# A change to a kernel

A Trainium2 kernel in Tile for eight cores. Each change is traced through the code before it is run; then its result is given, and at the end why.

## The inputs

From the reference program:

~~~python
D_MODEL = 1024
BATCH = 1
SEQ = 1024
DEPTH = 2
N_POOL_LAYERS = DEPTH // 2
N_ATTN_LAYERS = DEPTH - N_POOL_LAYERS
POOL_WINDOWS = (2, 4, 8, 16)
N_POOL_GROUPS = len(POOL_WINDOWS)
POOL_GROUP_WIDTH = D_MODEL // N_POOL_GROUPS
HEAD_DIM = 64
N_HEADS = D_MODEL // HEAD_DIM
Q_BLOCK = 128
ATTN_SCALE = HEAD_DIM ** -0.5
NEG_BIG = -1e30
N_GROUPS = 4
EXPERTS_PER_GROUP = 4
N_EXPERTS = N_GROUPS * EXPERTS_PER_GROUP
TOP_K = 2
D_EXPERT = D_MODEL // 4
EPS = 1e-6
kernel_name = "yoco_pool_fox_hmoe_trunk"
_drawn_inputs = setup_float32
def setup_float32(seed: int = 0) -> dict:
    key = jax.random.key(0)
    ks = jax.random.split(key, 21)
    f32 = jnp.float32
    D = D_MODEL
    HD_ALL = N_HEADS * HEAD_DIM
    GW = POOL_GROUP_WIDTH
    def nrm(k, shape, fan_in):
        return jax.random.normal(k, shape, f32) * fan_in ** -0.5
    def gain(k, shape):
        return 1.0 + 0.02 * jax.random.normal(k, shape, f32)
    return {
        "x": jax.random.normal(ks[0], (BATCH, SEQ, D), f32),
        "mix_norm": gain(ks[1], (DEPTH, D)),
        "ffn_norm": gain(ks[2], (DEPTH, D)),
        "pool_w": nrm(ks[3], (N_POOL_LAYERS, N_POOL_GROUPS, GW, GW), GW),
        "pool_scale": 0.5 + 0.05 * jax.random.normal(ks[4], (N_POOL_LAYERS, D), f32),
        "kv_norm": gain(ks[5], (D,)),
        "w_k": nrm(ks[6], (D, HD_ALL), D),
        "w_v": nrm(ks[7], (D, HD_ALL), D),
        "w_f": nrm(ks[8], (D, N_HEADS), D),
        "b_f": 2.0 + 0.5 * jax.random.normal(ks[9], (N_HEADS,), f32),
        "w_q": nrm(ks[10], (N_ATTN_LAYERS, D, HD_ALL), D),
        "w_o": nrm(ks[11], (N_ATTN_LAYERS, HD_ALL, D), HD_ALL),
        "router_g": nrm(ks[12], (DEPTH, D, N_GROUPS), D),
        "router_g_b": 0.01 * jax.random.normal(ks[13], (DEPTH, N_GROUPS), f32),
        "router_e": nrm(ks[14], (DEPTH, D, N_EXPERTS), D),
        "router_e_b": 0.01 * jax.random.normal(ks[15], (DEPTH, N_EXPERTS), f32),
        "w_gate": nrm(ks[16], (DEPTH, N_EXPERTS, D, D_EXPERT), D),
        "w_up": nrm(ks[17], (DEPTH, N_EXPERTS, D, D_EXPERT), D),
        "w_down": nrm(ks[18], (DEPTH, N_EXPERTS, D_EXPERT, D), D_EXPERT),
        "final_norm": gain(ks[19], (D,)),
    }
def setup_float32(seed=0):
    import zlib
    import numpy as np
    out = dict(_drawn_inputs(seed))
    spreads = {}
    factors = {'kv_norm': 3.462, 'router_g_b': 4.47, 'router_e_b': 3.584, 'final_norm': 2.836}
    for name, (base, spread) in spreads.items():
        noise = np.random.default_rng([zlib.crc32(name.encode()), seed]).standard_normal(out[name].shape)
        drawn = base * np.exp(spread * noise) if base else spread * noise
        out[name] = __import__('jax').numpy.asarray(drawn.astype(out[name].dtype))
    for name, factor in factors.items():
        out[name] = (out[name] * factor).astype(out[name].dtype)
    return out
def setup_inputs():
    return {k: jnp.asarray(v).astype(jnp.bfloat16) for k, v in setup_float32(0).items()}
~~~

## The kernel

This version passes the check below. Lines that stand in the diff are not repeated here, as marked.

~~~python
import numpy as np
import ml_dtypes
from concourse import mybir
import concourse.bass as bass
BF = mybir.dt.bfloat16
F32 = mybir.dt.float32
A = mybir.AluOpType
ACTF = mybir.ActivationFunctionType
AX = mybir.AxisListType
G = [list(range(8))]
EPS = 1e-6
# ... lines 12 to 23 stand in the diff
    tri_strict = (p[:, None] < p[None, :]).astype(np.float32)
    tri_incl = (p[:, None] <= p[None, :]).astype(np.float32)
    mask_qk = np.where(p[None, :] > p[:, None], NEG, 0.0)
# ... lines 27 to 34 stand in the diff
        for g, w in enumerate((2, 4, 8, 16)):
            for t in range(128):
                gt = c * 128 + t
                cnt = min(gt + 1, w)
                for s in range(gt - cnt + 1, gt + 1):
                    if s >= c * 128:
                        band[c, s - c * 128, g, t] += 1.0 / cnt
                    else:
                        bandh[c, s - (c * 128 - 16), g, t] += 1.0 / cnt
                band[c, t, g, t] -= 1.0
    return cb, cf, band.reshape(8 * 128, 512), bandh.reshape(8 * 16, 512)
def kernel(tc, ins, outs):
    nc = tc.nc
    bf = ml_dtypes.bfloat16
    cb_np, cf_np, band_np, bandh_np = _consts()
    cb_d = nc.inline_tensor(cb_np.astype(bf), name="cb_tab")
    cf_d = nc.inline_tensor(cf_np.astype(np.float32), name="cf_tab")
    band_d = nc.inline_tensor(band_np.astype(bf), name="band_tab")
    bandh_d = nc.inline_tensor(bandh_np.astype(bf), name="bandh_tab")
    pid = nc.sync.partition_id()
    with tc.sbuf_pool(name="cst", bufs=1) as cst, tc.sbuf_pool(name="wk", bufs=1) as wk, \
            tc.sbuf_pool(name="wp", bufs=2) as wp, \
            tc.psum_pool(name="psb", bufs=2) as psb, tc.psum_pool(name="psm", bufs=4) as psm:
        def sb(shape, dt, name, tag=None):
            return wk.tile(shape, dt, name=name, tag=tag or name)
        def mid(dt=F32, shape=None):
            return psm.tile(shape or ([128, 512] if dt == F32 else [128, 1024]), dt, name="mid", tag="mid")
        def big():
            return psb.tile([128, 1024], F32, name="big", tag="big")
        xs = sb([128, 1024], BF, "xs")
        xh = sb([16, 1024], BF, "xh")
        xrows = ins["x"].rearrange("b s d -> (b s) d")
        nc.sync.dma_start(out=xs[:], in_=xrows[bass.ds(pid * 128, 128), :])
        hst = nc.sync.snap(((pid + 7) % 8) * 128 + 112)
        nc.sync.dma_start(out=xh[:], in_=xrows[bass.ds(hst, 16), :])
        bnd = cst.tile([128, 4, 128], BF, name="bnd")
# ... lines 71 to 123 stand in the diff
        kin = sb([128, 8, 128], BF, "kin")
        qin = sb([128, 8, 128], BF, "qin")
        vin = sb([128, 8, 128], BF, "vin")
        lin = sb([128, 8, 2], F32, "lin")
# ... lines 128 to 146 stand in the diff
        gps = mid(BF)
# ... lines 148 to 159 stand in the diff
        def a2a(o, i, pat="R p S f -> S p R f", repeat=False, sizes=None):
            s = cc.sems[nsem[0]]
            nsem[0] += 1
# ... lines 163 to 215 stand in the diff
            nc.vector.tensor_scalar(out=pen[:], in0=lg[:, 0:4], scalar1=gmax[:], scalar2=NEG, op0=A.is_lt, op1=A.mult)
            em = sb([128, 16], F32, "em")
            nc.vector.tensor_tensor(out=em[:].rearrange("p (a b) -> p a b", a=4), in0=lg[:, 4:20].rearrange("p (a b) -> p a b", a=4),
                                    in1=pen[:].unsqueeze(2).broadcast_to([128, 4, 4]), op=A.add)
            top = sb([128, 8], F32, "top")
            nc.vector.max(out=top[:], in_=em[:])
            sel = sb([128, 16], BF, "sel")
            nc.vector.tensor_scalar(out=sel[:], in0=em[:], scalar1=top[:, 1:2], scalar2=None, op0=A.is_ge)
            pps = mid()
            nc.tensor.matmul(pps[:, 0:16], lhsT=tri_s, rhs=sel[:], start=True, stop=True)
            posx = sb([128, 16], F32, "posx")
            nc.vector.scalar_tensor_tensor(out=posx[:], in0=pps[:, 0:16], scalar=1.0, in1=sel[:], op0=A.add, op1=A.mult)
            posr = posx[:].rearrange("p (r j) -> p r j", j=2)
            P = sb([128, 2, 2, 8, 16], BF, "P")
            for j in range(2):
                nc.vector.tensor_tensor(out=P[:, j], in0=iota, in1=posr[:, :, j].unsqueeze(1).unsqueeze(3).broadcast_to([128, 2, 8, 16]), op=A.is_equal)
            ngm = sb([128, 1], F32, "ngm")
            nc.gpsimd.tensor_scalar(out=ngm[:], in0=gmax[:], scalar1=-1.0, scalar2=None, op0=A.mult)
            gex = sb([128, 4], F32, "gex")
            gsum = sb([128, 1], F32, "gsum")
            nc.scalar.activation(gex[:], lg[:, 0:4], ACTF.Exp, bias=ngm[:], accum_out=gsum[:])
            nv0 = sb([128, 1], F32, "nv0")
            nc.gpsimd.tensor_scalar(out=nv0[:], in0=top[:, 0:1], scalar1=-1.0, scalar2=None, op0=A.mult)
            eex = sb([128, 16], F32, "eex")
            nc.scalar.activation(eex[:], em[:], ACTF.Exp, bias=nv0[:])
            gat = sb([128, 16], F32, "gat")
            esum = sb([128, 1], F32, "esum")
            nc.vector.tensor_tensor_reduce(out=gat[:], in0=eex[:], in1=sel[:], scale=1.0, scalar=0.0, op0=A.mult, op1=A.add, accum_out=esum[:])
            den = sb([128, 1], F32, "den")
            nc.vector.tensor_tensor(out=den[:], in0=esum[:], in1=gsum[:], op=A.mult)
            nc.vector.reciprocal(den[:], den[:])
            nc.vector.tensor_scalar(out=gat[:], in0=gat[:], scalar1=den[:], scalar2=None, op0=A.mult)
            for j in range(2):
                xsrc = sb([128, 8, 8, CAP], BF, f"xsrc{j}")
                for kp in range(4):
                    xp = mid()
                    for kk in range(2):
                        k = 2 * kp + kk
                        nc.tensor.matmul(xp[:, kk * 256:kk * 256 + 256], lhsT=hn[:, k * 128:(k + 1) * 128],
                                         rhs=P[:, j].rearrange("p a b c -> p (a b c)"), start=True, stop=True)
                    for kk in range(2):
                        k = 2 * kp + kk
                        src = xp[:, kk * 256:kk * 256 + 256].rearrange("p (s r q) -> p s r q", s=2, r=8)
                        dst = xsrc[:, :, k, :].rearrange("p r (s q) -> p s r q", s=2)
                        if kk == 0:
                            nc.scalar.activation(dst, src, ACTF.Copy, scale=gc[:, 2 + l, k:k + 1])
                        else:
                            nc.vector.tensor_scalar(out=dst, in0=src, scalar1=gc[:, 2 + l, k:k + 1], scalar2=None, op0=A.mult)
                a2a(xin[l][j][:].rearrange("p r k s -> p r (k s)"), xsrc[:].rearrange("p r k s -> p r (k s)"))
            gps2 = mid(BF)
            gr_ = gat[:].rearrange("p (r j) -> p r j", j=2)
            for j in range(2):
                Pg = sb([128, 2, 8, 16], BF, f"Pg{j}")
                nc.gpsimd.tensor_tensor(out=Pg[:], in0=P[:, j], in1=gr_[:, :, j].unsqueeze(1).unsqueeze(3).broadcast_to([128, 2, 8, 16]), op=A.mult)
                for s in range(2):
                    nc.tensor.transpose(gps2[:, (2 * j + s) * 128:(2 * j + s + 1) * 128], Pg[:, s].rearrange("p r q -> p (r q)"), ident)
            GT = sb([128, 4, 128], BF, "GT")
            nc.vector.tensor_copy(GT[:].rearrange("p a b -> p (a b)"), gps2[:, 0:512])
            for j in range(2):
                wg, wu, wd = experts[j]
                x_ = xin[l][j]
                hh = sb([128, 2, 2, 8, 16], BF, f"hh{j}")
                for f in range(2):
                    gp = mid()
                    up = mid()
                    for k in range(8):
                        nc.tensor.matmul(gp[:, 0:256], lhsT=wg[:, k, f * 128:(f + 1) * 128], rhs=x_[:, :, k, :], start=k == 0, stop=k == 7)
                    for k in range(8):
                        nc.tensor.matmul(up[:, 0:256], lhsT=wu[:, k, f * 128:(f + 1) * 128], rhs=x_[:, :, k, :], start=k == 0, stop=k == 7)
                    sil = wp.tile([128, 256], F32, name="sil", tag="sil")
                    nc.scalar.activation(sil[:], gp[:, 0:256], ACTF.Silu)
                    v4 = lambda t: t.rearrange("p (r s q) -> p r s q", r=8, s=2)
                    nc.vector.tensor_tensor(out=hh[:, f].rearrange("p s r q -> p r s q"), in0=v4(up[:, 0:256]), in1=v4(sil[:]), op=A.mult)
                ysrc = sb([128, 2, 1024], BF, "ysrc", f"xsrc{j}")
                for s in range(2):
                    yp = big()
                    for f in range(2):
                        lh = hh[:, f, s].rearrange("p r q -> p (r q)")
                        for n in range(2):
                            nc.tensor.matmul(yp[:, 512 * n:512 * n + 512], lhsT=lh, rhs=wd[:, f, 512 * n:512 * n + 512], start=f == 0, stop=f == 1)
                    nc.scalar.activation(ysrc[:, s, 0:512], yp[:, 0:512], ACTF.Copy)
                    nc.vector.tensor_copy(ysrc[:, s, 512:1024], yp[:, 512:1024])
                a2a(yin[l][j][:].rearrange("p s d -> p (s d)"), ysrc[:].rearrange("p s d -> p (s d)"), pat="R (S a) d -> S (R a) d", sizes={"a": 16})
            cp = big()
            for j in range(2):
                for s in range(2):
                    for n in range(2):
                        nc.tensor.matmul(cp[:, 512 * n:512 * n + 512], lhsT=GT[:, 2 * j + s], rhs=yin[l][j][:, s, 512 * n:512 * n + 512],
                                         start=(j == 0 and s == 0), stop=(j == 1 and s == 1))
# ... lines 305 to 313 stand in the diff
            nc.vector.tensor_tensor(out=dst[:], in0=tp[:].rearrange("p (a b) -> p a b", a=8),
                                    in1=gc[:, vec, :].unsqueeze(2).broadcast_to([128, 8, 128]), op=A.mult)
        fps = mid()
        nc.tensor.matmul(fps[:, 0:16], lhsT=onesb[0:1, :], rhs=fbias[:], start=True, stop=False)
        for k in range(8):
            nc.tensor.matmul(fps[:, 0:16], lhsT=hTk[:, k], rhs=wf[:, k], start=False, stop=k == 7)
        z = sb([128, 16], F32, "z")
        nc.vector.tensor_copy(z[:], fps[:, 0:16])
        za = sb([128, 16], F32, "za")
        nc.scalar.activation(za[:], z[:], ACTF.Abs)
        nc.scalar.activation(za[:], za[:], ACTF.Exp, scale=-1.0)
        nc.scalar.activation(za[:], za[:], ACTF.Ln, bias=1.0)
        lf = sb([128, 8, 2], F32, "lf")
        zr = z[:].rearrange("p (s e) -> p s e", e=2)
        zar = za[:].rearrange("p (s e) -> p s e", e=2)
        for e in range(2):
            nc.vector.scalar_tensor_tensor(out=lf[:, :, 1 - e], in0=zr[:, :, e], scalar=0.0, in1=zar[:, :, e], op0=A.min, op1=A.subtract)
        a2a(lin[:], lf[:])
        def projT(wt, src, dst, scale):
            for hf in range(2):
                pp = mid()
                for s in range(4):
                    for k in range(8):
                        nc.tensor.matmul(pp[:, s * 128:(s + 1) * 128], lhsT=wt[:, k, (4 * hf + s) * 128:(4 * hf + s + 1) * 128], rhs=src[:, k], start=k == 0, stop=k == 7)
                nc.scalar.activation(dst[:, 4 * hf:4 * hf + 4].rearrange("p a b -> p (a b)"), pp[:], ACTF.Copy, scale=scale)
        ksrc = sb([128, 8, 128], BF, "ksrc")
        projT(wkk, hTk, ksrc, 1.0)
        a2a(kin[:], ksrc[:])
        qsrc = sb([128, 8, 128], BF, "qsrc")
        projT(wqq, hTq, qsrc, 0.125)
        a2a(qin[:], qsrc[:])
        vsrc = sb([128, 8, 128], BF, "vsrc")
        vp = big()
        for n in range(2):
            for k in range(8):
                nc.tensor.matmul(vp[:, 512 * n:512 * n + 512], lhsT=hTk[:, k], rhs=wvv[:, k, 512 * n:512 * n + 512], start=k == 0, stop=k == 7)
# ... lines 350 to 359 stand in the diff
        nc.gpsimd.memset(fq[:], 0.0)
# ... lines 361 to 449 stand in the diff
        invf = rms_inv(h, "fin")
        fo = sb([128, 1024], BF, "fo", "hn")
        nc.vector.scalar_tensor_tensor(out=fo[:], in0=h[:], scalar=invf[:], in1=fgb[:], op0=A.mult, op1=A.mult)
        a2a(fin[:], fo[:], pat="R p f -> S p R f", repeat=True)
        cctx.__exit__(None, None, None)
        nc.sync.dma_start(out=outs[0][0].rearrange("(r p) d -> p r d", p=128), in_=fin[:])
~~~

## The check

Each version is built for the chip and then run in the instruction-level simulator with its race detector on. The run must end, and the outputs must be finite and agree with the reference within bounds. A version can fail by a data race, a semaphore race, a deadlock, NaN or inf, wrong values, a read of memory that it has not written, or a refusal by the build. The simulator fills memory that was never written with NaN and refuses most reads of bytes that still belong to an earlier tile. Tile gives a tile its slot at its first write; tiles of one tag take their slots in the order in which the code first writes them, while other ready work may be reordered; a deadlock over slots is found when the kernel is built.

## Change 1, to the kernel above

~~~diff
--- before.py
+++ after.py
@@ -12,12 +12,7 @@
 CAP = 32
 NEG = -1e30
 def input_shard_spec():
-    e = ("core_a", "core_b", "hbm")
-    return {
-        "w_gate": (None, e, None, None),
-        "w_up": (None, e, None, None),
-        "w_down": (None, e, None, None),
-    }
+    return {}
 def _consts():
     p = np.arange(128)
     ident = np.eye(128)
@@ -27,8 +22,11 @@
     mask_kq = np.where(p[:, None] > p[None, :], NEG, 0.0)
     iota = np.zeros((128, 2, 8, 16), np.float32)
     iota[:] = (np.arange(2)[:, None, None] * 16 + np.arange(16)[None, None, :]) + 1.0
-    cb = np.concatenate([ident, tri_strict, mask_qk, mask_kq, np.ones((128, 128))], axis=1)
-    cf = np.concatenate([tri_incl, np.ones((128, 128)), iota.reshape(128, 256)], axis=1)
+    blk = np.zeros((128, 2, 128))
+    blk[64:, 0] = 1.0
+    blk[:64, 1] = 1.0
+    cb = np.concatenate([ident, tri_strict, mask_qk, mask_kq, np.ones((128, 128)), blk.reshape(128, 256)], axis=1)
+    cf = np.concatenate([tri_incl, np.ones((128, 128)), iota.reshape(128, 256), ident], axis=1)
     band = np.zeros((8, 128, 4, 128), np.float32)
     bandh = np.zeros((8, 16, 4, 128), np.float32)
     for c in range(8):
@@ -71,53 +69,57 @@
         bndh = cst.tile([16, 4, 128], BF, name="bndh")
         nc.sync.dma_start(out=bnd[:], in_=band_d[bass.ds(pid * 128, 128), :].rearrange("p (g t) -> p g t", g=4))
         nc.sync.dma_start(out=bndh[:], in_=bandh_d[bass.ds(pid * 16, 16), :].rearrange("p (g t) -> p g t", g=4))
-        cb = cst.tile([128, 5, 128], BF, name="cb")
-        nc.scalar.dma_start(out=cb[:], in_=cb_d[:, :].rearrange("p (a b) -> p a b", a=5))
-        cf = cst.tile([128, 512], F32, name="cf")
-        nc.scalar.dma_start(out=cf[:], in_=cf_d[:, :])
-        ident, tri_s, mqk, mkq, onesb = (cb[:, i] for i in range(5))
-        tri_f, ones_f = cf[:, 0:128], cf[:, 128:256]
-        iota = cf[:, 256:512].rearrange("p (s r q) -> p s r q", s=2, r=8)
-        pw = cst.tile([128, 4, 2, 256], BF, name="pw")
-        nc.scalar.dma_start(out=pw[:], in_=ins["pool_w"][0].rearrange("g (k p) d -> p g k d", p=128))
-        psc = cst.tile([128, 1024], BF, name="psc")
-        nc.scalar.dma_start(out=psc[:], in_=ins["pool_scale"][0:1, :].broadcast_to([128, 1024]))
-        fgb = cst.tile([128, 1024], BF, name="fgb")
+        cb = cst.tile([128, 7, 128], BF, name="cb")
         gr = cst.tile([40, 128], BF, name="gr")
         nc.scalar.dma_start(out=gr[0:16, :], in_=ins["mix_norm"].rearrange("l (k p) -> (l k) p", p=128))
         nc.scalar.dma_start(out=gr[16:32, :], in_=ins["ffn_norm"].rearrange("l (k p) -> (l k) p", p=128))
         nc.scalar.dma_start(out=gr[32:40, :], in_=ins["kv_norm"].rearrange("(k p) -> k p", p=128))
+        nc.scalar.dma_start(out=cb[:], in_=cb_d[:, :].rearrange("p (a b) -> p a b", a=7))
+        ident, tri_s, mqk, mkq, onesb = (cb[:, i] for i in range(5))
+        pw = cst.tile([128, 4, 2, 256], BF, name="pw")
+        nc.sync.dma_start(out=pw[:], in_=ins["pool_w"][0].rearrange("g (k p) d -> p g k d", p=128))
+        psc = cst.tile([128, 1024], BF, name="psc", tag="psc")
+        nc.sync.dma_start(out=psc[:], in_=ins["pool_scale"][0:1, :].broadcast_to([128, 1024]))
+        cf = cst.tile([128, 640], F32, name="cf")
+        nc.sync.dma_start(out=cf[:], in_=cf_d[:, :])
+        tri_f, ones_f, ident_f = cf[:, 0:128], cf[:, 128:256], cf[:, 512:640]
+        iota = cf[:, 256:512].rearrange("p (s r q) -> p s r q", s=2, r=8)
         rw = cst.tile([128, 2, 8, 20], BF, name="rw")
-        rbias = cst.tile([1, 2, 20], BF, name="rbias")
-        for l in range(2):
-            nc.scalar.dma_start(out=rw[:, l, :, 0:4], in_=ins["router_g"][l].rearrange("(k p) e -> p k e", p=128))
-            nc.scalar.dma_start(out=rw[:, l, :, 4:20], in_=ins["router_e"][l].rearrange("(k p) e -> p k e", p=128))
-            nc.scalar.dma_start(out=rbias[:, l, 0:4], in_=ins["router_g_b"][l:l + 1, :])
-            nc.scalar.dma_start(out=rbias[:, l, 4:20], in_=ins["router_e_b"][l:l + 1, :])
-        wf = cst.tile([128, 8, 16], BF, name="wf")
-        nc.scalar.dma_start(out=wf[:], in_=ins["w_f"].rearrange("(k p) e -> p k e", p=128))
-        fbias = cst.tile([1, 16], BF, name="fbias")
-        nc.scalar.dma_start(out=fbias[:], in_=ins["b_f"].rearrange("(o e) -> o e", o=1))
+        rbias = cst.tile([128, 2, 20], BF, name="rbias")
+        def load_router(l):
+            nc.sync.dma_start(out=rw[:, l, :, 0:4], in_=ins["router_g"][l].rearrange("(k p) e -> p k e", p=128))
+            nc.sync.dma_start(out=rw[:, l, :, 4:20], in_=ins["router_e"][l].rearrange("(k p) e -> p k e", p=128))
+            nc.sync.dma_start(out=rbias[:, l, 0:4], in_=ins["router_g_b"][l:l + 1, :].broadcast_to([128, 4]))
+            nc.sync.dma_start(out=rbias[:, l, 4:20], in_=ins["router_e_b"][l:l + 1, :].broadcast_to([128, 16]))
+        load_router(0)
         def load_experts(l):
             t = {}
             for j in range(2):
                 g = wk.tile([128, 8, 256], BF, name="eg", tag=f"eg{j}")
                 u = wk.tile([128, 8, 256], BF, name="eu", tag=f"eu{j}")
                 d = wk.tile([128, 2, 1024], BF, name="ed", tag=f"ed{j}")
-                nc.sync.dma_start(out=g[:], in_=ins["w_gate"][l, j].rearrange("(k p) f -> p k f", p=128))
-                nc.sync.dma_start(out=u[:], in_=ins["w_up"][l, j].rearrange("(k p) f -> p k f", p=128))
-                nc.sync.dma_start(out=d[:], in_=ins["w_down"][l, j].rearrange("(k p) f -> p k f", p=128))
+                eid = bass.ds(eids[j], 1)
+                nc.sync.dma_start(out=g[:], in_=ins["w_gate"][l, eid].rearrange("e (k p) f -> p (e k) f", p=128))
+                nc.sync.dma_start(out=u[:], in_=ins["w_up"][l, eid].rearrange("e (k p) f -> p (e k) f", p=128))
+                nc.sync.dma_start(out=d[:], in_=ins["w_down"][l, eid].rearrange("e (k p) f -> p (e k) f", p=128))
                 t[j] = (g, u, d)
             return t
+        eids = [nc.sync.snap(pid * 2), nc.sync.snap(pid * 2 + 1)]
         def load_sq(ap, tag):
             t = wk.tile([128, 8, 1024], BF, name="sq", tag=tag)
             for c in range(4):
                 nc.sync.dma_start(out=t[:, 2 * c:2 * c + 2], in_=ap[256 * c:256 * c + 256].rearrange("(k p) f -> p k f", p=128))
             return t
         experts0 = load_experts(0)
+        wf = cst.tile([128, 8, 16], BF, name="wf")
+        nc.sync.dma_start(out=wf[:], in_=ins["w_f"].rearrange("(k p) e -> p k e", p=128))
+        fbias = cst.tile([1, 16], BF, name="fbias")
+        nc.sync.dma_start(out=fbias[:], in_=ins["b_f"].rearrange("(o e) -> o e", o=1))
         wkk = load_sq(ins["w_k"], "sqk")
         wqq = load_sq(ins["w_q"][0], "sqq")
         wvv = load_sq(ins["w_v"], "sqv")
+        load_router(1)
+        fgb = cst.tile([128, 1024], BF, name="fgb", tag="psc")
         nc.sync.dma_start(out=fgb[:], in_=ins["final_norm"].rearrange("(o e) -> o e", o=1).broadcast_to([128, 1024]))
         xin = [[sb([128, 8, 8, CAP], BF, f"xin{l}{j}") for j in range(2)] for l in range(2)]
         yin = [[sb([128, 2, 1024], BF, f"yin{l}{j}") for j in range(2)] for l in range(2)]
@@ -128,19 +130,21 @@
         oin = sb([128, 8, 128], BF, "oin")
         fin = sb([128, 8, 1024], BF, "fin")
         shared = [t[:] for l in range(2) for t in xin[l] + yin[l]] + [kin[:], qin[:], vin[:], lin[:], oin[:], fin[:]]
-        sumsq_junk = sb([128, 1024], BF, "junk")
-        eps_t = cst.tile([128, 1], F32, name="eps_t")
-        nc.vector.memset(eps_t[:], EPS)
+        wz = cst.tile([128, 512], BF, name="wz")
+        nc.vector.memset(wz[:], 0.0)
+        wps = mid()
+        for _ in range(14):
+            nc.tensor.matmul(wps[:], lhsT=wz[:, 0:128], rhs=wz[:], start=True, stop=True)
         mhalf = cst.tile([128, 1], F32, name="mhalf")
         nc.gpsimd.memset(mhalf[:], -0.5)
         def rms_inv(src, name, parts=128):
             ss = sb([parts, 2], F32, name + "ss")
-            nc.scalar.activation(sumsq_junk[0:parts, 0:512], src[:, 0:512], ACTF.Square, accum_out=ss[:, 0:1])
+            sumsq_junk = sb([128, 1024], BF, "junk")
+            nc.scalar.activation(sumsq_junk[0:parts, 0:512], src[:, 0:512], ACTF.Square, scale=1.0 / 32, accum_out=ss[:, 0:1])
             nc.vector.tensor_tensor_reduce(out=sumsq_junk[0:parts, 512:1024], in0=src[:, 512:1024], in1=src[:, 512:1024],
-                                           scale=1.0, scalar=0.0, op0=A.mult, op1=A.add, accum_out=ss[:, 1:2])
+                                           scale=1.0 / 1024, scalar=0.0, op0=A.mult, op1=A.add, accum_out=ss[:, 1:2])
             ms = sb([parts, 1], F32, name + "ms")
-            nc.gpsimd.tensor_tensor(out=ms[:], in0=ss[:, 0:1], in1=ss[:, 1:2], op=A.add)
-            nc.gpsimd.tensor_scalar(out=ms[:], in0=ms[:], scalar1=1.0 / 1024, scalar2=EPS, op0=A.mult, op1=A.add)
+            nc.gpsimd.tensor_scalar(out=ms[:], in0=ss[:, 0:1], scalar1=ss[:, 1:2], scalar2=EPS, op0=A.add, op1=A.add)
             inv = sb([parts, 1], F32, name + "inv")
             nc.gpsimd.tensor_tensor(out=inv[:], in0=ms[:], in1=mhalf[0:parts], op=A.pow)
             return inv
@@ -148,12 +152,10 @@
         nc.tensor.transpose(gps[:, 0:40], gr[:], ident[0:40, 0:40])
         gc = cst.tile([128, 5, 8], F32, name="gc")
         nc.vector.tensor_copy(gc[:].rearrange("p a b -> p (a b)"), gps[:, 0:40])
-        rwg = cst.tile([128, 2, 8, 20], BF, name="rwg")
-        for l in range(2):
-            nc.gpsimd.tensor_tensor(out=rwg[:, l], in0=rw[:, l], in1=gc[:, 2 + l, :].unsqueeze(2).broadcast_to([128, 8, 20]), op=A.mult)
-        pw2 = pw
-        for k in range(2):
-            nc.gpsimd.tensor_tensor(out=pw2[:, :, k], in0=pw[:, :, k], in1=psc[:].rearrange("p (g d) -> p g d", g=4), op=A.mult)
+        rwg0 = cst.tile([128, 8, 20], F32, name="rwg0")
+        nc.gpsimd.tensor_tensor(out=rwg0[:], in0=rw[:, 0], in1=gc[:, 2, :].unsqueeze(2).broadcast_to([128, 8, 20]), op=A.mult)
+        rwg1 = cst.tile([128, 8, 20], BF, name="rwg1")
+        nc.gpsimd.tensor_tensor(out=rwg1[:], in0=rw[:, 1], in1=gc[:, 3, :].unsqueeze(2).broadcast_to([128, 8, 20]), op=A.mult)
         cctx = tc.collective(replica_groups=G, shared_outs=shared, sems=14)
         cc = cctx.__enter__()
         nsem = [0]
@@ -163,53 +165,74 @@
             kw = {"repeat": pat} if repeat else {"rearrange": pat}
             inc = cc.remote_dma_broadcast_einops(o, i, remote_sem=s, sizes=sizes, **kw)
             cc.wait_inc(s, inc, acquire=[o])
+        fl3 = lambda t: t[:].rearrange("p a b -> p (a b)")
         inv0 = rms_inv(xs, "n0")
         invh = rms_inv(xh, "n0h", 16)
-        nc.vector.tensor_scalar(out=bnd[:].rearrange("p a b -> p (a b)"), in0=bnd[:].rearrange("p a b -> p (a b)"), scalar1=inv0[:], scalar2=None, op0=A.mult)
-        nc.vector.tensor_scalar(out=bndh[:].rearrange("p a b -> p (a b)"), in0=bndh[:].rearrange("p a b -> p (a b)"), scalar1=invh[:], scalar2=None, op0=A.mult)
-        dT = sb([128, 8, 128], BF, "dT", "hT")
+        bhi = sb([128, 4, 128], BF, "bhi", "pT0")
+        blo = sb([128, 4, 128], BF, "blo", "pT1")
+        bhh = sb([16, 4, 128], BF, "bhh", "pT2")
+        nc.vector.tensor_scalar(out=fl3(bhi), in0=fl3(bnd), scalar1=inv0[:], scalar2=None, op0=A.mult)
+        nc.vector.scalar_tensor_tensor(out=fl3(blo), in0=fl3(bnd), scalar=inv0[:], in1=fl3(bhi), op0=A.mult, op1=A.subtract)
+        nc.gpsimd.tensor_scalar(out=fl3(bhh), in0=fl3(bndh), scalar1=invh[:], scalar2=None, op0=A.mult)
+        dTh = sb([128, 8, 128], BF, "dTh", "hT")
+        dTl = sb([128, 8, 128], BF, "dTl", "hTq")
         for half in range(2):
             dps = mid()
             for kk in range(4):
                 k = half * 4 + kk
                 o = dps[:, kk * 128:(kk + 1) * 128]
-                nc.tensor.matmul(o, lhsT=xs[:, k * 128:(k + 1) * 128], rhs=bnd[:, k // 2], start=True, stop=False)
-                nc.tensor.matmul(o, lhsT=xh[:, k * 128:(k + 1) * 128], rhs=bndh[:, k // 2], start=False, stop=True)
+                nc.tensor.matmul(o, lhsT=xs[:, k * 128:(k + 1) * 128], rhs=bhi[:, k // 2], start=True, stop=False)
+                nc.tensor.matmul(o, lhsT=xs[:, k * 128:(k + 1) * 128], rhs=blo[:, k // 2], start=False, stop=False)
+                nc.tensor.matmul(o, lhsT=xh[:, k * 128:(k + 1) * 128], rhs=bhh[:, k // 2], start=False, stop=True)
             for kk in range(4):
                 k = half * 4 + kk
                 o = dps[:, kk * 128:(kk + 1) * 128]
-                if k % 2:
-                    nc.scalar.activation(dT[:, k], o, ACTF.Copy, scale=gc[:, 0, k:k + 1])
-                else:
-                    nc.vector.tensor_scalar(out=dT[:, k], in0=o, scalar1=gc[:, 0, k:k + 1], scalar2=None, op0=A.mult)
+                nc.scalar.activation(dTh[:, k], o, ACTF.Copy, scale=gc[:, 0, k:k + 1])
+                nc.vector.scalar_tensor_tensor(out=dTl[:, k], in0=o, scalar=gc[:, 0, k:k + 1], in1=dTh[:, k], op0=A.mult, op1=A.subtract)
         yps = big()
-        for g in range(4):
-            for k in range(2):
-                nc.tensor.matmul(yps[:, g * 256:(g + 1) * 256], lhsT=dT[:, 2 * g + k], rhs=pw2[:, g, k], start=k == 0, stop=k == 1)
         h = sb([128, 1024], F32, "h")
         for s in range(2):
+            for g in (2 * s, 2 * s + 1):
+                for i, dT in enumerate((dTh, dTl)):
+                    for k in range(2):
+                        nc.tensor.matmul(yps[:, g * 256:(g + 1) * 256], lhsT=dT[:, 2 * g + k], rhs=pw[:, g, k], start=(i == 0 and k == 0), stop=(i == 1 and k == 1))
             sl = slice(512 * s, 512 * s + 512)
-            nc.vector.tensor_tensor(out=h[:, sl], in0=yps[:, sl], in1=xs[:, sl], op=A.add)
-        def normT(name):
+            nc.vector.tensor_tensor(out=h[:, sl], in0=yps[:, sl], in1=psc[:, sl], op=A.mult)
+            nc.vector.tensor_tensor(out=h[:, sl], in0=h[:, sl], in1=xs[:, sl], op=A.add)
+        def norm_hn(name):
             inv = rms_inv(h, name)
             hn = sb([128, 1024], BF, "hn")
             nc.scalar.activation(hn[:, 0:512], h[:, 0:512], ACTF.Copy, scale=inv[:])
             nc.vector.tensor_scalar(out=hn[:, 512:1024], in0=h[:, 512:1024], scalar1=inv[:], scalar2=None, op0=A.mult)
+            return inv, hn
+        def transposes(hn):
             tp = mid(BF)
             for k in range(8):
                 nc.tensor.transpose(tp[:, k * 128:(k + 1) * 128], hn[:, k * 128:(k + 1) * 128], ident)
-            return hn, tp
+            return tp
         def moe(l, experts):
-            hn, tp = normT(f"f{l}")
-            hT = sb([128, 8, 128], BF, "hT")
-            nc.scalar.activation(hT[:, 0:4].rearrange("p a b -> p (a b)"), tp[:, 0:512], ACTF.Copy)
-            nc.vector.tensor_copy(hT[:, 4:8].rearrange("p a b -> p (a b)"), tp[:, 512:1024])
+            lg = sb([128, 20], F32, "lg")
             lps = mid()
-            nc.tensor.matmul(lps[:, 0:20], lhsT=onesb[0:1, :], rhs=rbias[:, l], start=True, stop=False)
-            for k in range(8):
-                nc.tensor.matmul(lps[:, 0:20], lhsT=hT[:, k], rhs=rwg[:, l, k], start=False, stop=k == 7)
-            lg = sb([128, 20], F32, "lg")
-            nc.vector.tensor_copy(lg[:], lps[:, 0:20])
+            if l == 0:
+                tpf = big()
+                for k in range(8):
+                    nc.tensor.transpose(tpf[:, k * 128:(k + 1) * 128], h[:, k * 128:(k + 1) * 128], ident_f)
+                inv, hn = norm_hn("f0")
+                hT = sb([128, 8, 128], F32, "hT32", "xsrc0")
+                nc.scalar.activation(fl3(hT)[:, 0:512], tpf[:, 0:512], ACTF.Copy)
+                nc.vector.tensor_copy(fl3(hT)[:, 512:1024], tpf[:, 512:1024])
+                for k in range(8):
+                    nc.tensor.matmul(lps[:, 0:20], lhsT=hT[:, k], rhs=rwg0[:, k], start=k == 0, stop=k == 7)
+                nc.vector.scalar_tensor_tensor(out=lg[:], in0=lps[:, 0:20], scalar=inv[:], in1=rbias[:, l], op0=A.mult, op1=A.add)
+            else:
+                inv, hn = norm_hn("f1")
+                tp = transposes(hn)
+                hT = sb([128, 8, 128], BF, "hT")
+                nc.scalar.activation(fl3(hT)[:, 0:512], tp[:, 0:512], ACTF.Copy)
+                nc.vector.tensor_copy(fl3(hT)[:, 512:1024], tp[:, 512:1024])
+                for k in range(8):
+                    nc.tensor.matmul(lps[:, 0:20], lhsT=hT[:, k], rhs=rwg1[:, k], start=k == 0, stop=k == 7)
+                nc.vector.tensor_tensor(out=lg[:], in0=lps[:, 0:20], in1=rbias[:, l], op=A.add)
             gmax = sb([128, 1], F32, "gmax")
             nc.vector.tensor_reduce(out=gmax[:], in_=lg[:, 0:4], axis=AX.X, op=A.max)
             pen = sb([128, 4], F32, "pen")
@@ -305,9 +328,51 @@
             for n in range(2):
                 sl = slice(512 * n, 512 * n + 512)
                 nc.vector.tensor_tensor(out=h[:, sl], in0=cp[:, sl], in1=h[:, sl], op=A.add)
+            overflow(l, hn, sel, posx, gat)
+        def overflow(l, hn, sel, posx, gat):
+            nps = mid()
+            nc.tensor.matmul(nps[:, 0:16], lhsT=onesb, rhs=sel[:], start=True, stop=True)
+            cnt = sb([1, 16], mybir.dt.int32, "cnt")
+            nc.vector.tensor_copy(cnt[:], nps[0:1, 0:16])
+            cmx = sb([1, 1], mybir.dt.int32, "cmx")
+            nc.vector.tensor_reduce(out=cmx[:], in_=nps[0:1, 0:16], axis=AX.X, op=A.max)
+            over = nc.values_load(cmx[0:1, 0:1], min_val=0, max_val=128)
+            with tc.If(over > CAP):
+                go = sb([128, 16], F32, "go")
+                nc.vector.scalar_tensor_tensor(out=go[:], in0=posx[:], scalar=CAP + 0.5, in1=gat[:], op0=A.is_gt, op1=A.mult)
+                tp = transposes(hn)
+                hTg = sb([128, 8, 128], BF, "hTg", "hT")
+                nc.vector.tensor_tensor(out=hTg[:], in0=tp[:].rearrange("p (a b) -> p a b", a=8),
+                                        in1=gc[:, 2 + l, :].unsqueeze(2).broadcast_to([128, 8, 128]), op=A.mult)
+                for e in range(16):
+                    ce = nc.values_load(cnt[0:1, e:e + 1], min_val=0, max_val=128)
+                    with tc.If(ce > CAP):
+                        op = big()
+                        for f in range(2):
+                            g = sb([128, 8, 128], BF, "fbg", "pT0")
+                            u = sb([128, 8, 128], BF, "fbu", "pT1")
+                            d = sb([128, 1024], BF, "fbd", "pT2")
+                            fs = slice(128 * f, 128 * f + 128)
+                            nc.sync.dma_start(out=g[:], in_=ins["w_gate"][l, e, :, fs].rearrange("(k p) f -> p k f", p=128))
+                            nc.sync.dma_start(out=u[:], in_=ins["w_up"][l, e, :, fs].rearrange("(k p) f -> p k f", p=128))
+                            nc.sync.dma_start(out=d[:], in_=ins["w_down"][l, e, fs, :])
+                            gp = mid()
+                            for i, w in enumerate((g, u)):
+                                for k in range(8):
+                                    nc.tensor.matmul(gp[:, 128 * i:128 * i + 128], lhsT=w[:, k], rhs=hTg[:, k], start=k == 0, stop=k == 7)
+                            sil = wp.tile([128, 256], F32, name="sil", tag="sil")
+                            nc.scalar.activation(sil[:, 0:128], gp[:, 0:128], ACTF.Silu)
+                            ho = sb([128, 128], BF, "ho", "ho")
+                            nc.vector.tensor_tensor(out=ho[:], in0=gp[:, 128:256], in1=sil[:, 0:128], op=A.mult)
+                            for n in range(2):
+                                nc.tensor.matmul(op[:, 512 * n:512 * n + 512], lhsT=ho[:], rhs=d[:, 512 * n:512 * n + 512], start=f == 0, stop=f == 1)
+                        for n in range(2):
+                            sl = slice(512 * n, 512 * n + 512)
+                            nc.vector.scalar_tensor_tensor(out=h[:, sl], in0=op[:, sl], scalar=go[:, e:e + 1], in1=h[:, sl], op0=A.mult, op1=A.add)
         moe(0, experts0)
         experts1 = load_experts(1)
-        _, tp = normT("a1")
+        _, hn1 = norm_hn("a1")
+        tp = transposes(hn1)
         hTk = sb([128, 8, 128], BF, "hTk", "hT")
         hTq = sb([128, 8, 128], BF, "hTq")
         for dst, vec in ((hTk, 4), (hTq, 1)):
@@ -350,10 +415,11 @@
             nc.vector.tensor_copy(vsrc[:, 4 * n:4 * n + 4].rearrange("p a b -> p (a b)"), vp[:, 512 * n:512 * n + 512])
         a2a(vin[:], vsrc[:])
         woo = load_sq(ins["w_o"][0], "sqq")
-        KA = sb([128, 8, 128], BF, "KA")
-        KB = sb([128, 8, 128], BF, "KB")
-        QA = sb([128, 8, 128], BF, "QA")
-        QB = sb([128, 8, 128], BF, "QB")
+        flat = fl3
+        Kt = [sb([128, 8, 128], BF, f"Kt{e}") for e in range(2)]
+        Qt = [sb([128, 8, 128], BF, f"Qt{e}") for e in range(2)]
+        hd = [slice(64, 128), slice(0, 64)]
+        ag = [slice(0, 64), slice(64, 128)]
         fk = sb([128, 8, 128], BF, "fk")
         fq = sb([128, 8, 128], BF, "fq")
         nc.gpsimd.memset(fk[:], 0.0)
@@ -361,89 +427,141 @@
         for b0 in (0, 64):
             nc.gpsimd.memset(fk[:, :, b0 + 3:b0 + 5], 1.0)
             nc.gpsimd.memset(fq[:, :, b0:b0 + 3], 1.0)
-        qa0 = big()
-        for b in range(8):
-            nc.tensor.matmul(qa0[:, b * 128:(b + 1) * 128], lhsT=fq[:, b], rhs=ident, start=True, stop=True)
-        flat = lambda t: t[:].rearrange("p a b -> p (a b)")
-        nc.vector.tensor_copy(flat(QB)[0:64], qa0[0:64])
-        nc.scalar.activation(flat(QA)[64:128], qa0[64:128], ACTF.Copy)
-        nc.vector.tensor_copy(KA[0:64], kin[0:64])
-        nc.gpsimd.tensor_copy(KB[64:128], kin[64:128])
-        nc.vector.tensor_copy(QA[0:64], qin[0:64])
-        nc.gpsimd.tensor_copy(QB[64:128], qin[64:128])
-        va = sb([128, 8, 192], BF, "va")
-        nc.gpsimd.memset(va[:, :, 64:128], 1.0)
-        nc.vector.tensor_copy(va[:, :, 0:64], vin[:, :, 0:64])
-        nc.gpsimd.tensor_copy(va[:, :, 128:192], vin[:, :, 64:128])
+        va = sb([128, 8, 2, 66], BF, "va")
+        nc.gpsimd.memset(va[:, :, :, 64:66], 1.0)
         Fp = mid()
         nc.tensor.matmul(Fp[:, 0:16], lhsT=tri_f, rhs=lin[:].rearrange("p a b -> p (a b)"), start=True, stop=False)
         for r in range(7):
             for r2 in range(r + 1, 8):
                 nc.tensor.matmul(Fp[:, 2 * r2:2 * r2 + 2], lhsT=ones_f, rhs=lin[:, r], start=False, stop=(r == 6))
+        Fv = Fp[:, 0:16].rearrange("p (r e) -> p r e", e=2)
         Fr = sb([128, 8, 2], F32, "Fr")
-        Fv = Fp[:, 0:16].rearrange("p (r e) -> p r e", e=2)
-        nc.vector.tensor_scalar(out=Fr[:], in0=Fv, scalar1=-1.0, scalar2=None, op0=A.mult)
+        Fn = sb([128, 8, 2], F32, "Fn")
+        nc.vector.tensor_scalar(out=Fn[:], in0=Fv, scalar1=-1.0, scalar2=None, op0=A.mult)
+        prev = Fn
         for i in range(3):
-            hi = sb([128, 8, 2], BF, f"fhi{i}")
-            nc.vector.tensor_copy(hi[:], Fr[:])
-            for e in range(2):
-                nc.vector.tensor_copy(fk[:, :, 64 * e + i:64 * e + i + 1], hi[:, :, e:e + 1])
+            dst = fk[:].rearrange("p r (e c) -> p r e c", e=2)[:, :, :, i]
+            nc.vector.tensor_copy(dst, prev[:])
             if i < 2:
-                nc.vector.tensor_tensor(out=Fr[:], in0=Fr[:], in1=hi[:], op=A.subtract)
-        ka0 = big()
+                nc.vector.tensor_tensor(out=Fr[:], in0=prev[:], in1=dst, op=A.subtract)
+                prev = Fr
+        def aug_rows(src, dsts):
+            ps = big()
+            for b in range(8):
+                nc.tensor.matmul(ps[:, b * 128:(b + 1) * 128], lhsT=src[:, b], rhs=ident, start=True, stop=True)
+            nc.vector.tensor_copy(flat(dsts[0])[ag[0]], ps[ag[0]])
+            nc.scalar.activation(flat(dsts[1])[ag[1]], ps[ag[1]], ACTF.Copy)
+        def set_shift(val):
+            v = fq[:].rearrange("p r (e c) -> p r e c", e=2)
+            nc.vector.tensor_copy(v[:, :, :, 3], val)
+            nc.vector.tensor_tensor(out=v[:, :, :, 4], in0=val, in1=v[:, :, :, 3], op=A.subtract)
+            aug_rows(fq, Qt)
+        aug_rows(fk, Kt)
+        sqj = sb([128, 8, 128], BF, "sqj", "junk")
+        nc.scalar.activation(flat(sqj), flat(kin), ACTF.Square)
+        km = sb([128, 2], F32, "km")
+        for e in range(2):
+            kp = big()
+            for n in range(2):
+                nc.tensor.matmul(kp[:, 512 * n:512 * n + 512], lhsT=cb[:, 5 + e], rhs=flat(sqj)[:, 512 * n:512 * n + 512], start=True, stop=True)
+            nc.vector.tensor_reduce(out=km[:, e:e + 1], in_=kp[:], axis=AX.X, op=A.max)
+        for e in range(2):
+            nc.gpsimd.tensor_copy(Kt[e][hd[e]], kin[hd[e]])
+            nc.gpsimd.tensor_copy(Qt[e][hd[e]], qin[hd[e]])
+        sq2 = sb([128, 8, 128], BF, "sq2", "pT0")
+        nc.scalar.activation(flat(sq2), flat(qin), ACTF.Square)
+        qk = sb([128, 8, 128], BF, "qk", "pT1")
+        nc.vector.tensor_tensor(out=flat(qk), in0=flat(qin), in1=flat(kin), op=A.mult)
+        qp = mid()
+        e01 = cb[:, 5:7, 0]
         for b in range(8):
-            nc.tensor.matmul(ka0[:, b * 128:(b + 1) * 128], lhsT=fk[:, b], rhs=ident, start=True, stop=True)
-        nc.vector.tensor_copy(flat(KB)[0:64], ka0[0:64])
-        nc.scalar.activation(flat(KA)[64:128], ka0[64:128], ACTF.Copy)
-        osrc = sb([128, 8, 128], BF, "osrc", "ksrc")
-        for c in (1, 0):
-            mneg = sb([128, 4, 2], F32, f"mneg{c}")
-            for bi in range(4):
-                b = 4 * c + bi
-                for e, (Q, K) in enumerate(((QB, KB), (QA, KA))):
+            nc.tensor.matmul(qp[:, 2 * b:2 * b + 2], lhsT=sq2[:, b], rhs=e01, start=True, stop=True)
+            nc.tensor.matmul(qp[:, 16 + 2 * b:18 + 2 * b], lhsT=qk[:, b], rhs=e01, start=True, stop=True)
+        bnd2 = sb([128, 8, 2], F32, "bnd2")
+        nc.vector.scalar_tensor_tensor(out=bnd2[:], in0=qp[:, 0:16].rearrange("p (r e) -> p r e", e=2), scalar=1.03,
+                                       in1=km[:].unsqueeze(1).broadcast_to([128, 8, 2]), op0=A.mult, op1=A.mult)
+        half = cst.tile([128, 16], F32, name="half")
+        nc.gpsimd.memset(half[:], 0.5)
+        bm = sb([128, 8, 2], F32, "bm")
+        nc.gpsimd.tensor_tensor(out=bm[:].rearrange("p a b -> p (a b)"), in0=bnd2[:].rearrange("p a b -> p (a b)"), in1=half[:], op=A.pow)
+        sh = sb([128, 8, 2], F32, "sh")
+        nc.vector.scalar_tensor_tensor(out=sh[:], in0=Fn[:], scalar=-1.0, in1=bm[:], op0=A.mult, op1=A.subtract)
+        bad = sb([128, 8, 2], F32, "bad")
+        nc.vector.tensor_tensor(out=bad[:], in0=bm[:], in1=qp[:, 16:32].rearrange("p (r e) -> p r e", e=2), op=A.subtract)
+        badb = sb([128, 16], BF, "badb")
+        nc.vector.tensor_scalar(out=badb[:], in0=bad[:].rearrange("p a b -> p (a b)"), scalar1=70.0, scalar2=None, op0=A.is_gt)
+        bps = mid()
+        nc.tensor.matmul(bps[:, 0:16], lhsT=onesb, rhs=badb[:], start=True, stop=True)
+        bflag = sb([1, 1], mybir.dt.int32, "bflag")
+        nc.vector.tensor_reduce(out=bflag[:], in_=bps[0:1, 0:16], axis=AX.X, op=A.max)
+        set_shift(sh[:])
+        nc.gpsimd.tensor_copy(va[:, :, 0, 0:64], vin[:, :, 64:128])
+        nc.gpsimd.tensor_copy(va[:, :, 1, 0:64], vin[:, :, 0:64])
+        unsafe = nc.values_load(bflag[0:1, 0:1], min_val=0, max_val=128)
+        with tc.If(unsafe > 0):
+            zero = sb([128, 8, 2], F32, "zero")
+            nc.vector.memset(zero[:], 0.0)
+            set_shift(zero[:])
+            mneg = sb([128, 8, 2], F32, "mneg")
+            for b in range(8):
+                for e in range(2):
                     sp = big()
                     nk = (b + 1) * 128
                     for n0 in range(0, nk, 512):
                         n1 = min(nk, n0 + 512)
                         last = n1 == nk
-                        nc.tensor.matmul(sp[:, n0:n1], lhsT=Q[:, b], rhs=flat(K)[:, n0:n1], start=True, stop=not last)
+                        nc.tensor.matmul(sp[:, n0:n1], lhsT=Qt[e][:, b], rhs=flat(Kt[e])[:, n0:n1], start=True, stop=not last)
                         if last:
                             nc.tensor.matmul(sp[:, nk - 128:nk], lhsT=ident, rhs=mqk, start=False, stop=True)
-                    nc.vector.tensor_reduce(out=mneg[:, bi, e:e + 1], in_=sp[:, 0:nk], axis=AX.X, op=A.max, negate=True)
-            hi = sb([128, 4, 2], BF, f"mhi{c}")
-            nc.vector.tensor_copy(hi[:], mneg[:])
-            nc.vector.tensor_tensor(out=mneg[:], in0=mneg[:], in1=hi[:], op=A.subtract)
+                    nc.vector.tensor_reduce(out=mneg[:, b, e:e + 1], in_=sp[:, 0:nk], axis=AX.X, op=A.max, negate=True)
+            set_shift(mneg[:])
+        osrc = sb([128, 8, 128], BF, "osrc", "ksrc")
+        npt = [0]
+        for c in (1, 0):
             for e in range(2):
-                nc.vector.tensor_copy(fq[:, 4 * c:4 * c + 4, 64 * e + 3:64 * e + 4], hi[:, :, e:e + 1])
-                nc.vector.tensor_copy(fq[:, 4 * c:4 * c + 4, 64 * e + 4:64 * e + 5], mneg[:, :, e:e + 1])
-            qa = mid()
-            for bi in range(4):
-                nc.tensor.matmul(qa[:, bi * 128:(bi + 1) * 128], lhsT=fq[:, 4 * c + bi], rhs=ident, start=True, stop=True)
-            nc.vector.tensor_copy(flat(QB)[0:64, 512 * c:512 * c + 512], qa[0:64])
-            nc.scalar.activation(flat(QA)[64:128, 512 * c:512 * c + 512], qa[64:128], ACTF.Copy)
-            for e, (Q, K) in enumerate(((QB, KB), (QA, KA))):
+                K, Q = Kt[e], Qt[e]
                 op = mid()
-                nj = 4 * c + 4
-                for j in range(nj):
-                    q0 = max(0, (j - 4 * c) * 128)
-                    sp = mid()
-                    diag = j >= 4 * c
-                    nc.tensor.matmul(sp[:, q0:512], lhsT=K[:, j], rhs=flat(Q)[:, 512 * c + q0:512 * c + 512], start=True, stop=not diag)
-                    if diag:
-                        nc.tensor.matmul(sp[:, q0:q0 + 128], lhsT=ident, rhs=mkq, start=False, stop=True)
-                    pT = wp.tile([128, 512], BF, name="pT", tag="pT", bufs=4)
-                    nc.scalar.activation(pT[:, q0:512], sp[:, q0:512], ACTF.Exp)
-                    lh = va[:, j, 64:192] if e == 0 else va[:, j, 0:128]
-                    nc.tensor.matmul(op[:, q0:512], lhsT=lh, rhs=pT[:, q0:512], start=j == 0, stop=j == nj - 1)
-                rec = wp.tile([128, 512], F32, name="rec", tag="rec")
-                so, oo = (slice(0, 64), slice(64, 128)) if e == 0 else (slice(64, 128), slice(0, 64))
-                nc.vector.reciprocal(rec[oo], op[so])
-                nc.vector.tensor_tensor(out=flat(osrc)[oo, 512 * c:512 * c + 512], in0=op[oo], in1=rec[oo], op=A.mult)
+                opv = op[:, 0:264].rearrange("p (q d) -> p q d", q=4)
+                first = True
+                for j0 in range(0, 4 * c + 4, 2):
+                    sp = big()
+                    pT = sb([128, 1024], BF, "pT", f"pT{npt[0] % 4}")
+                    npt[0] += 1
+                    lay = []
+                    for j in (j0, j0 + 1):
+                        q0 = max(0, j - 4 * c)
+                        w = 512 - 128 * q0
+                        if j == j0:
+                            base = 0
+                        else:
+                            base = lay[0][3] if lay[0][3] + w <= 512 else 512
+                        lay.append((j, q0, base, w))
+                        o = sp[:, base:base + w]
+                        diag = j >= 4 * c
+                        nc.tensor.matmul(o, lhsT=K[:, j], rhs=flat(Q)[:, 512 * c + 128 * q0:512 * c + 512], start=True, stop=not diag)
+                        if diag:
+                            nc.tensor.matmul(sp[:, base:base + 128], lhsT=ident, rhs=mkq, start=False, stop=True)
+                    tot = lay[1][2] + lay[1][3]
+                    nc.scalar.activation(pT[:, 0:tot], sp[:, 0:tot], ACTF.Exp)
+                    for j, q0, base, w in lay:
+                        for q in range(q0, 4):
+                            nc.tensor.matmul(opv[:, q, 0:65], lhsT=pT[:, base + 128 * (q - q0):base + 128 * (q - q0) + 128], rhs=va[:, j, e, 0:65],
+                                             start=first, stop=(j == 4 * c + q), skip_group_check=True)
+                            first = False
+                rec = sb([128, 4], F32, f"rec{c}{e}")
+                nc.vector.reciprocal(rec[:], opv[:, :, 64])
+                nc.vector.tensor_tensor(out=osrc[:, 4 * c:4 * c + 4, hd[e]], in0=opv[:, :, 0:64], in1=rec[:].unsqueeze(2).broadcast_to([128, 4, 64]), op=A.mult)
         a2a(oin[:], osrc[:])
+        otp = mid(BF)
+        for k in range(8):
+            nc.tensor.transpose(otp[:, k * 128:(k + 1) * 128], oin[:, k], ident)
+        oT = sb([128, 8, 128], BF, "oT", "hT")
+        nc.scalar.activation(fl3(oT)[:, 0:512], otp[:, 0:512], ACTF.Copy)
+        nc.vector.tensor_copy(fl3(oT)[:, 512:1024], otp[:, 512:1024])
         wop = big()
         for n in range(2):
             for k in range(8):
-                nc.tensor.matmul(wop[:, 512 * n:512 * n + 512], lhsT=oin[:, k], rhs=woo[:, k, 512 * n:512 * n + 512], start=k == 0, stop=k == 7)
+                nc.tensor.matmul(wop[:, 512 * n:512 * n + 512], lhsT=oT[:, k], rhs=woo[:, k, 512 * n:512 * n + 512], start=k == 0, stop=k == 7)
             sl = slice(512 * n, 512 * n + 512)
             nc.vector.tensor_tensor(out=h[:, sl], in0=wop[:, sl], in1=h[:, sl], op=A.add)
         moe(1, experts1)
~~~

### Trace

1. Hunks in diff order.
- `input_shard_spec` returns `{}`, so each core sees all 16 experts.
- `_consts`: `cb` grows to 7 blocks (`blk`), `cf` to 640 columns (`ident`).
- Loads: DMAs move between queues; `rbias` goes to 128 partitions; expert loads use `eids`; `fgb` shares tag `psc`.
- Warm-up matmuls on `wps`; `rms_inv` rescaled; `rwg` split into `rwg0` (F32) and `rwg1`.
- Pool layer: hi/lo splits in tags `pT0`..`pT2`, `hT`, `hTq`; `psc` applied after the matmul.
- `moe`: F32 router for layer 0, with `hT32` in tag `xsrc0`.
- `overflow`: `values_load` and nested `tc.If`.
- Attention: bound-based shift, guarded fallback, paired score tiles, transposed output, `oT`.

2. Expert indices. `ins["w_gate"][l, eid]` is [1,1024,256]. In "p (e k) f", e has stride 1024·256, which equals 8·(128·256), so the merge is exact. `w_down` gives k=2 in the same way. `eids` are `pid*2` and `pid*2+1`, at most 15. Routing views `gat` as "(r j)", so core r owns 2r+j. `eids` is assigned before `load_experts(0)` runs. The indices agree.

3. Shared tag `psc`. Could the `fgb` DMA deadlock, since it is written in code before `in1=psc[:, sl]`? It needs psc released, hence `yps`, `dTh/dTl`, `pw`, `xs`, `xh`, `bnd`, `gc`. Their loads are all sync or scalar DMAs earlier in the code than `fgb`. `rwg1` on GpSimd needs `load_router(1)`, which also precedes it. No producer sits behind `fgb`, so the wait ends.

4. SBUF, bytes per partition.
- wk large tiles: xs, xh 4096; experts 24576; three sq 49152; xin 16384; yin 16384; kin/qin/vin/oin 8192; fin 16384; junk 2048; hT, hTq 4096; h 4096; hn 2048; P 1024; xsrc 8192; Pg 1024; GT 1024; hh 2048; k/q/vsrc 6144; Kt, Qt, fk, fq 12288; va 2112; pT0-3 8192; ho 256. Sum 189760.
- cst about 16060: bnd and bndh 2048, cb 1792, gr 256, pw 4096, psc 2048, cf 2560, wz 1024, the rest small.
- wp: sil 2048.
- Small wk tiles, rounded to 32 bytes: about 2400.

The total is about 210270. The Trainium skill's SBUF page gives 224−16, about 208 KiB. About 2.5 KB remain. Against the old version, `rec` (4096), one 2048 tile and 960 of `va` went, while pT grew by 4096, so the total is close to the old one. PSUM stays 2·2+4·1 = 8 banks.

5. `rms_inv`. ACT squares x/32, which is x²/1024; the DVE half uses scale 1/1024. `ms` = ss0+ss1+EPS, with one pointer and one immediate scalar. This is the same mean as before. The warm-up reads `wz`, fully memset, and nothing reads `wps`.

6. Pool layer. `blo` is bnd·inv minus the rounded `bhi`, and `dTl` is built likewise. Each column group in `dps` runs start, middle, stop before the next start, so a later bank clear cannot hurt a finished sum. `yps` does the same per g. `h` = yps·psc + xs matches the old weight scaling by output column.

7. Layer 0 router. F32 transposes of `h` go to the F32 `tpf` with `ident_f`, types equal. The logits are inv·Σ hT·(rw·gain) + bias, with `inv` per token and `rbias` on all 128 partitions. `hT32` is 4096 bytes, as is xsrc0, and its readers precede the first `xsrc0` write. This is consistent.

8. `overflow`. Does it hold a slot that its own body needs? `cp` is consumed before it, `nps` is read before the If, and `hn` stays for `transposes`. `hTg` takes tag `hT`, whose earlier tenant (dTh or the layer-1 hT) has finished. `fbg/fbu/fbd` are 2048 bytes in pT slots. Counts lie in 0..128. The old version was right with only 32 positions, so the branch is probably idle; if taken, it adds only choices with posx above 32.5. No collective sits inside, so divergent cores do not hang one another.

9. Attention operands. `lin` index 0 is the odd head (`1 - e`), and `hd[0]`=64:128 matches. `Kt[0]` gets aug rows 0:64 from `fk` columns 0:64 and data rows 64:128 from `kin`. `Qt` is filled the same way, so every row is written. `fk` holds three pieces of −F and ones at 3,4; `fq` holds ones at 0..2 and the shift at 3,4. The score is q·k − F_k + shift_q.

10. Shift bound. `km` is the maximum key norm squared per head through block e; `qp` columns 0:16 give |q|² and 16:32 give the self dot product, all 32 written. `bm`=sqrt(1.03·|q|²·km), so with F falling the score stays at or below about zero. The diagonal score is at least −70 unless flagged, and e⁻⁷⁰ is about 4e-31, nonzero in F32 and bf16. With k scaled by 3.462, |k| is near 28 and |q| near 1, so the flag is unlikely; the fallback would subtract the true row maximum. No NaN source appears.

11. Score tiles. For c=1, j0=0: widths 512, 512, bases 0, 512, total 1024. For j0=4: 512 and 384, bases 0 and 512, total 896. For j0=6: 256 and 128, bases 0 and 256, total 384. Each exp range has no gap, and no matmul crosses a bank. At j0=6 the first group finishes its mask before the second group's start clears bits.

12. `op` accumulation. Are four q groups open in one bank safe? Only the first matmul has start=True; q=1..3 use disjoint columns 66q..66q+64 and find clear bits. The Trainium skill's PSUM page names exactly this idiom: `first_mm` once, later groups overwrite where the bit is clear. Could q=1 run before q=0? The q=0 matmul is the tile's first write and takes the slot; the rest follow on one queue. Column 64 carries the ones of `va`, giving the denominator.

13. Output. `osrc` is [token, block, dims], and `hd[e]` matches the `vin` half in `va`. The exchange gives `oin` [my tokens, R, dims]; transposing each k gives lhsT for `woo[:, k]`. The layout agrees. The a2a count is 8+5+1=14, equal to `sems=14`.

14. Engine legality. GpSimd touches only SBUF in the new lines; the DVE operations take one PSUM tensor each; `pow` with `half` mirrors `mhalf`. The int32 reductions are maxima, not sums. The builder's handling of `values_load` and `tc.If` inside the collective is not visible.

15. Weighing. No certain fault was found. The riskiest new access is the multi-group accumulation into `op`, closed by `first = False` after the single start. Residual risk is the tight SBUF total and builder rules around If. The forecast is a pass.

Verdict before the run: it passes the check (chance of passing: 79 in 100).

### Result

The version passed the check.

## Why change 1 passed

A near version deadlocked:

~~~text
concourse.bass_interp.DeadlockException: Deadlock detected!
Tile sqj_2097 (needed by I-2098, InstActivation from kernel.py::461) is waiting for a slot of tag 'junk' of pool 'wk' (bufs=1); all of that tag's slots are held by junk_188.
If the tiles on a line above must be live at the same time, raise bufs= for their tag or give some of them another tag.
Core 0, ins I-2101, InstMatmult from kernel.py::466 deadlocked waiting for instruction I-2098, InstActivation from kernel.py::461 to complete in instruction I-2101
Core 0, ins I-2102, InstMatmult from kernel.py::466 deadlocked waiting for instruction I-2098, InstActivation from kernel.py::461 to complete in instruction I-2102
[cut]
~~~

From that version to this one:

~~~diff
--- before.py
+++ after.py
@@ -131,5 +131,4 @@
         fin = sb([128, 8, 1024], BF, "fin")
         shared = [t[:] for l in range(2) for t in xin[l] + yin[l]] + [kin[:], qin[:], vin[:], lin[:], oin[:], fin[:]]
-        sumsq_junk = sb([128, 1024], BF, "junk")
         wz = cst.tile([128, 512], BF, name="wz")
         nc.vector.memset(wz[:], 0.0)
@@ -141,4 +140,5 @@
         def rms_inv(src, name, parts=128):
             ss = sb([parts, 2], F32, name + "ss")
+            sumsq_junk = sb([128, 1024], BF, "junk")
             nc.scalar.activation(sumsq_junk[0:parts, 0:512], src[:, 0:512], ACTF.Square, scale=1.0 / 32, accum_out=ss[:, 0:1])
             nc.vector.tensor_tensor_reduce(out=sumsq_junk[0:parts, 512:1024], in0=src[:, 512:1024], in1=src[:, 512:1024],
~~~

The place that could most easily have broken is tag `junk` in pool `wk`, opened with `bufs=1`. The change adds a second kind of tenant there: `sqj = sb([128, 8, 128], BF, "sqj", "junk")`. In this version `sumsq_junk = sb([128, 1024], BF, "junk")` stands inside `rms_inv`, so each call makes its own tile: xs, xh, "f0", "a1", then `sqj`, then "f1" and "fin". Each `sumsq_junk`'s last access is inside its own call, and the last reads of `sqj` are the `kp` matmuls, so each tile can be released before the next first write, and the slot passes along in code order.

In the near version one tile was made before `rms_inv` and reused by every call. Its last accesses are in the "f1" and "fin" calls, written after `sqj`. Those depend on `h`, hence on the attention output, the scores, `km`, and so on `sqj`, which waits for the slot. The message says so: `sqj_2097` waits for tag 'junk' and "all of that tag's slots are held by junk_188". The matmuls I-2101 and I-2102 wait for the activation I-2098.

The deciding rule is that a tile holds its slot until all its accessors are done, and the message agrees. The old passing kernel also had one long-lived junk tile; there the printed lines put no other tile in that tag.

On a chip. No chip run of this version is shown, and a pass in the simulator leaves that open.

The trace in hindsight. The forecast was right. No step decided it: the trace missed the real risk. Step 4 counts junk only as 2048 bytes, step 5 checks only the arithmetic of `rms_inv`, and step 9 onward never names `sqj`, so the slot order of `junk` went unexamined. Step 3 did ask the slot question, but for `psc`.

Step 10 says "`km` is the maximum key norm squared per head through block e". That holds with block e read as `cb[:, 5 + e]`, which selects the head's 64 rows; the reduction runs over `kp[:]`, all 1024 columns.

Step 8 rested on a guess ("probably idle"), and steps 14 and 15 left the If rules and the tight space open. The pass settles that the build accepts both. It does not show whether either guarded branch ran.

To carry over. When a change puts a new tile into an existing tag of a `bufs=1` pool, check that the earlier tile's last accessor, in later helper calls too, does not depend on the new tile; a scratch tile made once outside a helper lives until the helper's last call.
